# A change to a kernel

A Trainium2 kernel in Tile for eight cores. Each change is traced through the code before it is run; then its result is given, and at the end why.

## The inputs

From the reference program:

~~~python
D_MODEL = 1024
BATCH = 1
SEQ = 1024
DEPTH = 2
N_MIXERS = 2
N_LAYERS_A = (DEPTH + N_MIXERS - 1) // N_MIXERS
N_LAYERS_B = DEPTH // N_MIXERS
LRU_WIDTH = D_MODEL
LRU_HEADS = 4
LRU_HEAD_DIM = LRU_WIDTH // LRU_HEADS
CONV_WIDTH = 4
LRU_C = 8.0
MIN_RAD = 0.9
MAX_RAD = 0.999
POOL_WINDOWS = (2, 4, 8, 16)
POOL_GROUPS = len(POOL_WINDOWS)
POOL_GROUP_DIM = D_MODEL // POOL_GROUPS
D_FF = 4 * D_MODEL
N_MOD = 6
EPS = 1e-6
kernel_name = "hybrid_rglru_multiscale_pool_adaln"
_drawn_inputs = setup_float32
def setup_float32(seed: int = 0) -> dict:
    key = jax.random.key(0)
    ks = jax.random.split(key, 26)
    f32 = jnp.float32
    nrm = lambda k, shape, s: (jax.random.normal(k, shape, f32) * s)
    d, w, hd, na, nb = D_MODEL, LRU_WIDTH, LRU_HEAD_DIM, N_LAYERS_A, N_LAYERS_B
    rad = jnp.sqrt(jax.random.uniform(ks[15], (na, w), f32, MIN_RAD ** 2, MAX_RAD ** 2))
    return {
        "x": nrm(ks[0], (BATCH, SEQ, d), 1.0),
        "c": nrm(ks[1], (BATCH, d), 1.0),
        "w_mod": nrm(ks[2], (DEPTH, d, N_MOD * d), 0.5 * d ** -0.5),
        "b_mod": nrm(ks[3], (DEPTH, N_MOD * d), 0.02),
        "norm_mix_g": 1.0 + nrm(ks[4], (DEPTH, d), 0.05),
        "norm_ffn_g": 1.0 + nrm(ks[5], (DEPTH, d), 0.05),
        "lru_w_y": nrm(ks[6], (na, d, w), d ** -0.5),
        "lru_b_y": nrm(ks[7], (na, w), 0.02),
        "lru_w_in": nrm(ks[8], (na, d, w), d ** -0.5),
        "lru_b_in": nrm(ks[9], (na, w), 0.02),
        "lru_conv_w": nrm(ks[10], (na, CONV_WIDTH, w), CONV_WIDTH ** -0.5),
        "lru_conv_b": nrm(ks[11], (na, w), 0.02),
        "lru_w_a": nrm(ks[12], (na, LRU_HEADS, hd, hd), hd ** -0.5),
        "lru_b_a": nrm(ks[13], (na, LRU_HEADS, hd), 0.02),
        "lru_w_x": nrm(ks[14], (na, LRU_HEADS, hd, hd), hd ** -0.5),
        "lru_b_x": nrm(ks[16], (na, LRU_HEADS, hd), 0.02),
        "lru_lambda": jnp.log(rad) - jnp.log1p(-rad),
        "lru_w_out": nrm(ks[17], (na, w, d), w ** -0.5),
        "lru_b_out": nrm(ks[18], (na, d), 0.02),
        "pool_w": nrm(ks[19], (nb, POOL_GROUPS, POOL_GROUP_DIM, POOL_GROUP_DIM), POOL_GROUP_DIM ** -0.5),
        "pool_scale": 1.0 + nrm(ks[20], (nb, d), 0.1),
        "ffn_w1": nrm(ks[21], (DEPTH, d, D_FF), d ** -0.5),
        "ffn_w2": nrm(ks[22], (DEPTH, D_FF, d), D_FF ** -0.5),
        "final_norm_g": 1.0 + nrm(ks[23], (d,), 0.05),
    }
def setup_float32(seed=0):
    import zlib
    import numpy as np
    out = dict(_drawn_inputs(seed))
    spreads = {}
    factors = {'norm_mix_g': 3.223,
     'lru_b_y': 8.0,
     'lru_b_in': 5.359,
     'lru_conv_b': 5.288,
     'lru_b_a': 8.0,
     'lru_b_x': 8.0,
     'lru_b_out': 8.0,
     'norm_ffn_g': 3.31,
     'pool_scale': 3.232}
    for name, (base, spread) in spreads.items():
        noise = np.random.default_rng([zlib.crc32(name.encode()), seed]).standard_normal(out[name].shape)
        drawn = base * np.exp(spread * noise) if base else spread * noise
        out[name] = __import__('jax').numpy.asarray(drawn.astype(out[name].dtype))
    for name, factor in factors.items():
        out[name] = (out[name] * factor).astype(out[name].dtype)
    return out
def setup_inputs():
    return {k: jnp.asarray(v).astype(jnp.bfloat16) for k, v in setup_float32(0).items()}
~~~

## The kernel

This version passes the check below. Parts that the changes do not touch are left out, as marked.

~~~python
import numpy as np
import ml_dtypes
from concourse import mybir
import concourse.bass as bass
from concourse.libnrt import get_dma_mask_from_physical, logical_to_physical_core_id, PhysicalAddress
F32 = mybir.dt.float32
BF = mybir.dt.bfloat16
ALU = mybir.AluOpType
ACT = mybir.ActivationFunctionType
EPS = 1e-6
WINS = (2, 4, 8, 16)
def input_shard_spec():
    h = "hbm"
    return {
        "lru_w_y": (None, None, h), "lru_w_in": (None, None, h),
        "lru_b_y": (None, h), "lru_b_in": (None, h),
        "lru_conv_w": (None, None, h), "lru_conv_b": (None, h),
        "lru_w_a": (None, h, None, None), "lru_w_x": (None, h, None, None),
        "lru_b_a": (None, h, None), "lru_b_x": (None, h, None),
        "lru_lambda": (None, h), "lru_w_out": (None, h, None),
        "ffn_w1": (None, None, h), "ffn_w2": (None, h, None),
    }
# ... lines 23 to 48 left out
def kernel(tc, ins, outs):
    nc = tc.nc
    out = outs[0]
    POOL = mybir.EngineType.Pool
    EO = {POOL, mybir.EngineType.PE, mybir.EngineType.Activation, mybir.EngineType.DVE}
# ... lines 54 to 61 left out
    with es:
# ... lines 63 to 68 left out
        V, S, G, PE = nc.vector, nc.scalar, nc.gpsimd, nc.tensor
        def mm(name="mm"):
            return pp.tile([128, 512], F32, name=name, tag="mm")
        def sm(name="sm"):
            return ps.tile([128, 512], F32, name=name, tag="sm")
        def T(shape, dt, name, tag=None):
            return cp.tile(shape, dt, name=name, tag=tag or name)
        SYNC = mybir.DependencyInfo(mybir.DependencyClass.Sync, mybir.DependencyReason.DATA)
        issued = []
        pace = [4]
        def load(dst, src):
            i = nc.sync.dma_start(out=dst, in_=src)
            if len(issued) >= pace[0]:
                tc.add_manual_dep(i.ins, issued[-pace[0]], SYNC, reason="load pacing")
            issued.append(i.ins.name)
            return i
        def load_split(dst, src, n):
            k = dst.shape[1] // n
            for i in range(n):
                load(dst[:, i * k:(i + 1) * k], src[:, i * k:(i + 1) * k])
# ... lines 89 to 97 left out
        dum = T([128, 1], F32, "dum")
        V.memset(dum[:], 1.0)
        ones = T([128, 128], BF, "ones")
        V.memset(ones[:], 1.0)
        def table(func):
            S.activation(dum[:], dum[:], func)
        lamr = T([4, 128], BF, "lamr")
        S.dma_start(out=lamr[:], in_=ins["lru_lambda"].rearrange("l (t p) -> (l t) p", p=128))
        crow = T([8, 128], BF, "crow")
        nc.sync.dma_start(out=crow[:], in_=ins["c"][0, :].rearrange("(t p) -> t p", p=128))
        wm1 = T([128, 8, 256], BF, "wm1")
        wmv = ins["w_mod"].rearrange("l (k p) e -> l p k e", p=128)
        for i in range(2):
            load(wm1[:, 4 * i:4 * i + 4, :], wmv[0, :, 4 * i:4 * i + 4, bass.ds(pid * 256, 256)])
        gmr = T([16, 128], BF, "gmr")
        nc.sync.dma_start(out=gmr[:], in_=ins["norm_mix_g"].rearrange("l (t p) -> (l t) p", p=128))
        xtt = T([128, 2, 1024], BF, "xtt")
        xt = [xtt[:, i] for i in range(2)]
# ... lines 116 to 122 left out
        cst = T([128, 32], F32, "cst")
        nc.sync.dma_start(out=cst[:], in_=cst_d[bass.ds(pid, 1), :, :].rearrange("r p c -> (r p) c"))
        prmA = T([24, 128], BF, "prmA")
        prmB = T([44, 128], BF, "prmB")
        def rows_load(tile, srcs):
            a = 0
            for n, src in srcs:
                G.dma_start(out=tile[a:a + n, :], in_=src)
                a += n
# ... lines 132 to 138 left out
        def load_w1(l, hfs=(0, 1)):
            if hfs[0] == 0:
                w1[l] = wp.tile([128, 8, 2048], BF, name=f"w1_{l}", tag="wff")
            v = ins["ffn_w1"][l].rearrange("(k p) f -> p k f", p=128)
            for hf in hfs:
                for i in range(8):
                    load(w1[l][:, i, hf * 1024:(hf + 1) * 1024], v[:, i, hf * 1024:(hf + 1) * 1024])
        def load_w2(l, lo, hi):
            if lo == 0:
                w2[l] = wp.tile([128, 16, 1024], BF, name=f"w2_{l}", tag="wff")
            v = ins["ffn_w2"][l].rearrange("(k p) f -> p k f", p=128)
            for i in range(lo, hi):
                load(w2[l][:, i:i + 1], v[:, i:i + 1])
        idb = T([128, 128], BF, "idb")
        V.tensor_copy(idb[:], idf[:])
        wps0 = [None]
        def warm(n):
            w_ = sm("warm")
            for i in range(n):
                PE.matmul(w_[:, 0:128], lhsT=ones[:], rhs=ones[:], start=True, stop=True)
        with tc.collective(replica_groups=[list(range(8))],
# ... lines 160 to 219 left out
            wmm = wp.tile([128, 8, 1280], BF, name="wmm", tag="wff")
# ... lines 221 to 248 left out
            def halo_tr():
                for d in range(8):
                    PE.transpose(hxb[:, d, :], xh[:, d * 128:(d + 1) * 128], idb[0:4, 0:4])
            def halo_st():
                for d in range(8):
                    PE.matmul(hsp[:, 0:4], lhsT=ones[:], rhs=hsq[:, d, :], start=d == 0, stop=d == 7)
# ... lines 255 to 260 left out
            def rt_tr(i):
                for d in range(8):
                    rtb = rts[d // 4][:].bitcast(BF).rearrange("p (a c) -> p a c", a=4)
                    PE.transpose(rtb[:, d % 4, i * 128:(i + 1) * 128], xt[i][:, d * 128:(d + 1) * 128], idb[:])
            rt_tr(0)
            halo_tr()
            S.copy(hxs[:], hxb)
            S.activation(hsq[:], hxb, ACT.Square)
            rt_tr(1)
            halo_st()
# ... lines 271 to 285 left out
            def ht_tr(i):
                for d in (0, 4, 1, 5, 2, 6, 3, 7):
                    PE.transpose(htb[d // 4][:, d % 4, i * 128:(i + 1) * 128], xn[i][:, d * 128:(d + 1) * 128], idb[:])
# ... lines 289 to 293 left out
            V.tensor_copy(gm[:], gmp[:].bitcast(BF)[:, 0:16])
            hxn = T([128, 8, 4], F32, "hxn")
            V.tensor_tensor(hxn[:], hxs[:], hst[:].unsqueeze(1).broadcast_to([128, 8, 4]), ALU.mult)
            dg = T([128, 16, 128], BF, "dg")
            def diag(q):
                V.tensor_scalar(dg[:, q, :], idb[:], PA[:, 4 + q:5 + q], None, ALU.mult)
            warm(14)
            mt1 = T([128, 16], F32, "mt1")
            V.tensor_copy(mt1[:].rearrange("p (r a) -> p r a", a=2), mtp[:, 0:16].rearrange("p (a r) -> p r a", a=2))
            A0 = T([128, 8], F32, "A0")
            V.scalar_tensor_tensor(out=A0[:], in0=mt1[:, 8:16], scalar=1.0, in1=gm[:, 0:8], op0=ALU.add, op1=ALU.mult)
            hT = T([128, 8, 260], BF, "hT")
            hx = T([128, 8, 4], F32, "hx")
# ... lines 307 to 314 left out
            PA = T([128, 24], F32, "PA")
# ... lines 316 to 318 left out
            for q in (0, 4, 8, 12, 1, 5, 9, 13):
                diag(q)
            xr = T([128, 4, 260], BF, "xr")
            for fp in range(2):
                xp = [mm("xin") for _ in range(2)]
                for ki, k in enumerate((0, 4, 1, 5, 2, 6, 3, 7)):
                    for a in range(2):
                        f = 2 * fp + a
                        PE.matmul(xp[a][:, 0:260], lhsT=win[:, k, f * 128:(f + 1) * 128], rhs=hT[:, k, :], start=ki == 0, stop=ki == 7)
                f = 2 * fp
                S.activation(xr[:, f, :], xp[0][:, 0:260], ACT.Identity, bias=PA[:, f:f + 1])
                V.tensor_scalar(xr[:, f + 1, :], xp[1][:, 0:260], PA[:, f + 1:f + 2], None, ALU.add)
                V.tensor_scalar(xr[:, f:f + 2, 0:4], xr[:, f:f + 2, 0:4], cst[:, 24:25], None, ALU.mult)
                if fp == 0:
                    ppb = sm("ppb")
                    PE.transpose(ppb[:].bitcast(BF)[:, 0:44], prmB[:], idb[0:44, 0:44])
                    PB = T([128, 44], F32, "PB")
                    V.tensor_copy(PB[:], ppb[:].bitcast(BF)[:, 0:44])
                    bah = T([128, 8], F32, "bah")
                    V.tensor_scalar(bah[:], PB[:, 0:8], 0.5, None, ALU.mult)
                    kps = sm("kps")
                    PE.transpose(kps[:, 0:4], ll[:], idf[0:4, 0:4])
                    k2 = T([128, 4], F32, "k2")
                    V.tensor_scalar(k2[:], kps[:, 0:4], 4.0, None, ALU.mult)
                    for q in (2, 6, 10, 14, 3, 7, 11, 15):
                        diag(q)
            ygp = []
            def wy_mm(f):
                p_ = mm("yg")
                for k in range(8):
                    PE.matmul(p_[:, 0:256], lhsT=wy[:, k, f * 128:(f + 1) * 128], rhs=hT[:, k, 4:260], start=k == 0, stop=k == 7)
                ygp.append(p_)
            xc = T([128, 4, 256], BF, "xc")
            def conv(f):
                p_ = mm("cv") if f < 2 else sm("cv2")
                for k in range(4):
                    PE.matmul(p_[:, 0:256], lhsT=dg[:, k * 4 + f, :], rhs=xr[:, f, 1 + k:257 + k], start=k == 0, stop=k == 3)
                V.tensor_scalar(xc[:, f, :], p_[:, 0:256], PA[:, 20 + f:21 + f], None, ALU.add)
# ... lines 357 to 359 left out
            av = thr
            tl = T([128, 4, 256], F32, "tl")
            uu = thi
            snd = T([128, 8], F32, "snd")
            def gate(f):
                hh, jt = f // 2, f % 2
                p_ = mm("gate")
                for g, w in enumerate((wa, wx)):
                    for it in range(2):
                        PE.matmul(p_[:, g * 256:g * 256 + 256], lhsT=w[:, 2 * hh + it, jt * 128:(jt + 1) * 128],
                                  rhs=xc[:, 2 * hh + it, :], start=it == 0, stop=it == 1)
                S.activation(thr[:, f, :], p_[:, 0:256], ACT.Tanh, bias=bah[:, f:f + 1], scale=0.5, accum_out=thsum[:, f:f + 1])
                S.activation(thi[:, f, :], p_[:, 256:512], ACT.Tanh, bias=bah[:, 4 + f:5 + f], scale=0.5)
            def gate_v(f):
                V.tensor_scalar(thr[:, f, :], thr[:, f, :], 1.0, k2[:, f:f + 1], ALU.add, ALU.mult)
                V.scalar_tensor_tensor(out=uu[:, f, :], in0=thi[:, f, :], scalar=1.0, in1=xc[:, f, :], op0=ALU.add, op1=ALU.mult)
            def head(hh):
                hs_ = slice(2 * hh, 2 * hh + 2)
                S.activation(tl[:, hs_, :], thr[:, hs_, :], ACT.Tanh, scale=-0.5)
                S.activation(av[:, hs_, :], thr[:, hs_, :], ACT.Exp)
            def head_u(hh):
                hs_ = slice(2 * hh, 2 * hh + 2)
                V.scalar_tensor_tensor(out=uu[:, hs_, :], in0=av[:, hs_, :], scalar=1.0, in1=uu[:, hs_, :], op0=ALU.add, op1=ALU.mult)
            for f in range(3):
                conv(f)
            gate(0)
            conv(3)
            gate_v(0)
            gate(1)
            gate_v(1)
            gate(2)
            gate_v(2)
            head(0)
            gate(3)
            gate_v(3)
            head(1)
# ... lines 396 to 401 left out
            P_ = T([128, 4, 256], BF, "P_", tag="xn1")
            def prods(f):
                V.tensor_tensor_scan(P_[:, f, :], av[:, f, :], zcol[:].broadcast_to([128, 256]), 1.0, ALU.mult, ALU.add)
# ... lines 405 to 408 left out
            def mod_mm(q0, n):
                mp = sm("mp")
                for q in range(n):
                    for k in range(8):
                        PE.matmul(mp[:, q:q + 1], lhsT=wmm[:, k, (q0 + q) * 128:(q0 + q + 1) * 128], rhs=condT[:, k:k + 1], start=k == 0, stop=k == 7)
                return mp
            def mod_rows(q0, n, bias, rows, sem, mp):
                if q0 == 0:
                    ms = T([128, n], F32, f"ms{q0}")
                    V.tensor_copy(ms[:], mp[:, 0:n])
                    prods(1)
                else:
                    ms = mp
                mt = sm("mt")
# ... lines 423 to 427 left out
            for hh in range(2):
                S.activation(tl[:, 2 * hh:2 * hh + 2, :], tl[:, 2 * hh:2 * hh + 2, :], ACT.Sqrt)
            mod_rows(0, 4, bm2, rows2, sems[2], mod_mm(0, 4))
            warm(46)
            G.tensor_tensor(uu[:, 1, :], uu[:, 1, :], tl[:, 1, :], ALU.mult)
            G.tensor_tensor(uu[:, 3, :], uu[:, 3, :], tl[:, 3, :], ALU.mult)
            V.tensor_tensor(uu[:, 0, :], uu[:, 0, :], tl[:, 0, :], ALU.mult)
            G.tensor_tensor(uu[:, 2, :], uu[:, 2, :], tl[:, 2, :], ALU.mult)
            for f in (0, 1, 3, 2):
                V.tensor_tensor_scan(tl[:, f, :], av[:, f, :], uu[:, f, :], 0.0, ALU.mult, ALU.add)
            V.tensor_copy(snd[:, 4:8].unsqueeze(2), tl[:, :, 255:256])
            pt = sm("pt")
            PE.transpose(pt[0:8, 0:128], snd[:], idf[:])
            prow = T([8, 128], F32, "prow")
            gl = T([128, 4, 256], BF, "gl", tag="gl")
            for f in range(4):
                S.activation(gl[:, f, :], ygp[f][:, 0:256], ACT.Gelu_apprx_tanh, bias=PB[:, 8 + f:9 + f])
            V.tensor_copy(prow[:], pt[0:8, 0:128])
            V.tensor_tensor(tl[:, 0, :], tl[:, 0, :], gl[:, 0, :], ALU.mult)
            inc = cc.remote_dma_broadcast_einops(pfx[:], prow[:], remote_sem=sems[1], repeat="R q p -> S (R q) p")
            cc.wait_inc(sems[1], inc, acquire=[pfx[:]])
            prods(2)
            prods(3)
            for f in range(4):
                G.tensor_tensor(P_[:, f, :], P_[:, f, :], gl[:, f, :], ALU.mult)
                if f == 0:
                    G.tensor_tensor(tl[:, 1, :], tl[:, 1, :], gl[:, 1, :], ALU.mult)
            table(ACT.Sqrt)
            qr_f = T([128, 8, 256], BF, "qr_f", tag="xtt")
            qr_l = T([128, 2, 1024], BF, "qr_l", tag="wm1")
            zh = T([16, 1024], BF, "zh")
            ev = T([128, 8, 1024], BF, "ev", tag="ev")
            mp2 = sm("mp2")
            PE.transpose(mp2[:, 0:32], rows2[:], idf[0:32, 0:32])
            warm(20)
            mt2 = T([128, 32], F32, "mt2")
            V.tensor_copy(mt2[:], mp2[:, 0:32])
# ... lines 465 to 467 left out
            def ffn_mod(l, sc, sh):
                V.scalar_tensor_tensor(out=Af[l][:], in0=sc, scalar=1.0, in1=PB[:, 12 + 8 * l:20 + 8 * l], op0=ALU.add, op1=ALU.mult)
                V.tensor_copy(shb[l][:], sh)
            ffn_mod(0, scf0, shf0)
            gbo = T([128, 8], F32, "gbo")
            V.scalar_tensor_tensor(out=gbo[:], in0=gtm0, scalar=0.5, in1=PB[:, 28:36], op0=ALU.mult, op1=ALU.mult)
            gth = T([128, 8], F32, "gth")
            V.tensor_scalar(gth[:], gtm0, 0.5, None, ALU.mult)
            for f in range(2, 4):
                V.tensor_tensor(tl[:, f, :], tl[:, f, :], gl[:, f, :], ALU.mult)
            for i in range(4):
                G.memset(ev[:, 2 * i:2 * i + 2, :].bitcast(F32), 0.0)
            G.memset(qr_l[:].bitcast(F32), 0.0)
            pb = sm("pb")
            PE.transpose(pb[:, 0:64], pfx[:], idf[0:64, 0:64])
            warm(16)
            pbv = pb[:, 0:64].rearrange("p (r q) -> p q r", q=8)
            Am = T([128, 4, 8], F32, "Am")
            Em = T([128, 4, 8], F32, "Em")
            def cb(a, b):
                return cst[:, a:b].unsqueeze(1).broadcast_to([128, 4, 8])
# ... lines 489 to 492 left out
            V.tensor_tensor_scan(hin[:].rearrange("p q r -> p (q r)"), Am[:].rearrange("p q r -> p (q r)"),
                                 Em[:].rearrange("p q r -> p (q r)"), 0.0, ALU.mult, ALU.add)
            yv = T([128, 4, 256], BF, "yv", tag="xn0")
            def yvf(f):
                V.scalar_tensor_tensor(out=yv[:, f, :], in0=P_[:, f, :], scalar=hin[:, f, 7:8], in1=tl[:, f, :], op0=ALU.mult, op1=ALU.add)
            for f in range(4):
                yvf(f)
            loc = [sems[7]]
            def sibling(arm, dst, src, sem):
                peer = int(arm) ^ 1
                pa = PhysicalAddress.from_phys(peer)
                mask = get_dma_mask_from_physical(int(arm), peer)
                cc.remote_dma(dst, src, remote_sem=sem, local_sem=loc[0], pid=pa.pnc, routing_id=pa.rid, dma_engine_mask=mask)
            def pair_send(dst, src, sem):
                for arm in tc.SwitchCoreId([POOL], n=128):
                    sibling(arm, dst, src, sem)
                cc.wait_inc(sem, 16, acquire=[dst])
# ... lines 510 to 514 left out
            def wop(d):
                o = (d % 4) // 2 * 256
                return wps[2 * (d // 4) + d % 2][:, o:o + 256]
            for fs_, ds_ in (((0,), range(8)), ((1,), range(8)), *(((2, 3), (d,)) for d in range(8))):
              for d in ds_:
                for f in fs_:
                    PE.matmul(wop(d), lhsT=wout[:, f, d * 128:(d + 1) * 128],
                              rhs=yv[:, f, :], start=(f == 0 and d % 4 < 2), stop=f == 3, skip_group_check=True)
            x1 = T([128, 8, 256], F32, "x1")
            def qmd(d):
                src = wop(d)
                if d % 2 == 0:
                    return S.activation(qm[:, d, :], src, ACT.Identity, scale=gth[:, d:d + 1], bias=gbo[:, d:d + 1])
                else:
                    return V.tensor_scalar(qm[:, d, :], src, gth[:, d:d + 1], gbo[:, d:d + 1], ALU.mult, ALU.add)
            for i in range(4):
                qmd(2 * i)
                qlast = qmd(2 * i + 1)
# ... lines 533 to 538 left out
            S.copy(mp1[:], mp1p[:, 0:6])
            warm(16)
            V.tensor_copy(xA[:, :, 256:257], shb[0][:].unsqueeze(2))
            def norm_x(d, l):
                S.activation(xA[:, d, 0:256], x1[:, d, :], ACT.Copy, scale=Af[l][:, d:d + 1])
            def norm_sq(d, c=0):
                if d < 4:
                    G.tensor_tensor(sqb[:, d, c:256], x1[:, d, c:256], x1[:, d, c:256], ALU.mult)
                elif d < 6:
                    V.tensor_tensor(sqb[:, d, c:256], x1[:, d, c:256], x1[:, d, c:256], ALU.mult)
                else:
                    S.activation(sqb[:, d, c:256], x1[:, d, c:256], ACT.Square)
            us = T([128, 16, 256], BF, "us", tag="wout")
            cv = [T([128, 16], F32, f"cv{l}") for l in range(2)]
            mses = [None]
            def ffn_up(l, extra=None):
                s_ = rot.tile([128, 256], F32, name="s_", tag="s_", bufs=1)
                NG = 5
                grp = [mm("up") for _ in range(NG)]
                stp = sm("stp")
                def stat(k):
                    PE.matmul(stp[:, 0:256], lhsT=ones[:], rhs=sqb[:, k, :], start=k == 0, stop=k == 1)
                V.tensor_tensor(sqb[:, 0:2, :], sqb[:, 0:2, :], sqb[:, 2:4, :], ALU.add)
                V.tensor_tensor(sqb[:, 4:6, :], sqb[:, 4:6, :], sqb[:, 6:8, :], ALU.add)
                V.tensor_tensor(sqb[:, 0:2, :], sqb[:, 0:2, :], sqb[:, 4:6, :], ALU.add)
                pend = []
                def second():
                    while pend:
                        f, t_ = pend.pop()
                        if f % 2:
                            S.activation(t_[:], t_[:], ACT.Relu)
                            S.activation(us[:, f, :], t_[:], ACT.Square)
                        else:
                            V.scalar_tensor_tensor(out=us[:, f, :], in0=t_[:], scalar=0.0, in1=t_[:], op0=ALU.max, op1=ALU.mult)
                def evac(f, p_):
                    S.copy(cv[l][:, f:f + 1], p_[:, 256:257])
                    t_ = rot.tile([128, 256], BF, name="t_", tag="t_", bufs=3)
                    V.scalar_tensor_tensor(out=t_[:], in0=s_[:], scalar=cv[l][:, f:f + 1], in1=p_[:, 0:256], op0=ALU.mult, op1=ALU.add)
                    second()
                    pend.append((f, t_))
                for k in range(8):
                    for f in range(NG):
                        PE.matmul(grp[f][:, 0:257], lhsT=w1[l][:, k, f * 128:(f + 1) * 128], rhs=xA[:, k, 0:257], start=k == 0, stop=k == 7)
                    if k == 7:
                        stat(0)
                        stat(1)
                mse = rot.tile([128, 256], F32, name="mse", tag="mse", bufs=1)
                mses[0] = mse
                V.tensor_scalar(mse[:], stp[:, 0:256], 1.0 / 1024, EPS, ALU.mult, ALU.add)
                S.activation(s_[:], mse[:], ACT.Sqrt)
                for f in range(NG):
                    evac(f, grp[f])
                for f in range(NG, 16):
                    p_ = mm("up2")
                    for k in range(8):
                        PE.matmul(p_[:, 0:257], lhsT=w1[l][:, k, f * 128:(f + 1) * 128], rhs=xA[:, k, 0:257], start=k == 0, stop=k == 7)
                    evac(f, p_)
                    if extra is not None:
                        extra(f)
                second()
                return mse
        gbc = T([128, 1024], BF, "gbc", tag="xh")
        bandG = T([128, 4, 256], BF, "bandG", tag="xn1")
        bandA = T([128, 4, 256], BF, "bandA", tag="xn2")
        bfx = T([128, 4, 32], BF, "bfx")
        wpl = T([128, 8, 256], BF, "wpl")
        issued.append(qlast.ins.name)
        pace[0] = 1
        load_w2(0, 0, 1)
        pace[0] = 4
        load_w2(0, 1, 16)
        with tc.collective(replica_groups=[list(range(8))], shared_outs=[rows3[:], qr_f[:], qr_l[:], zh[:], ev[:]], sems=24) as cc1:
            cc = cc1
# ... lines 612 to 617 left out
                V.tensor_tensor(x1[:, d, :], x1[:, d, :], qr_m[d // 2][:, d % 2, :], ALU.add)
                norm_x(d, 0)
            load(gbc[:], ins["final_norm_g"][:].partition_broadcast(128))
            load(bandG[:], band_d[:, :, :])
            load(bfx[:], first_d[bass.ds(pid, 1), :, :, :].rearrange("r p g c -> (r p) g c"))
            load(wpl[:], ins["pool_w"][0].rearrange("g (i p) j -> p (g i) j", p=128))
            load_w1(1)
            for d in range(8):
                norm_sq(d)
            mt3 = T([128, 48], F32, "mt3")
            shm1, scm1, gtm1, shf1, scf1, gtf1 = (mt3[:, 8 * i:8 * i + 8] for i in range(6))
            A1 = T([128, 8], F32, "A1")
            gs1 = T([128, 8], F32, "gs1")
# ... lines 631 to 633 left out
            def layer1_mod(f):
# ... lines 635 to 643 left out
                V.tensor_tensor(g_lo[:], rows3[:], g_hi[:], ALU.subtract)
                V.scalar_tensor_tensor(out=A1[:], in0=scm1, scalar=1.0, in1=gm[:, 8:16], op0=ALU.add, op1=ALU.mult)
                V.tensor_tensor(gs1[:], gtm1, PB[:, 36:44], ALU.mult)
                G.tensor_copy(bandA[:], bandG[:])
                G.tensor_copy(bandA[:, :, 0:16], bfx[:, :, 0:16])
            mse = ffn_up(0, layer1_mod)
            load_w2(1, 0, 10)
            r2 = rot.tile([128, 256], F32, name="r2", tag="jk", bufs=1)
            V.reciprocal(r2[:], mse[:])
            qf = T([128, 8, 256], BF, "qf", tag="hT")
            xb2 = T([128, 8, 256], BF, "xb2", tag="dg")
            x2 = x1
            def arrive(ds):
                for d in ds:
                    V.tensor_tensor(xb2[:, d, :], x1[:, d, :], qr_f[:, d, :], ALU.add)
                    S.activation(sqb[:, d, :], xb2[:, d, :], ACT.Square)
            def arrive2(ds):
                for d in ds:
                    V.tensor_tensor(x2[:, d, :], x1[:, d, :], qr_f[:, d, :], ALU.add)
            pieces = ((0, 1), (2, 3), (4, 5), (6,), (7,))
            for i, ds in enumerate(pieces):
                p_ = mm("dn")
                for a, d in enumerate(ds):
                    for f in range(16):
                        PE.matmul(p_[:, a * 256:a * 256 + 256], lhsT=w2[0][:, f, d * 128:(d + 1) * 128],
                                  rhs=us[:, f, :], start=f == 0, stop=f == 15)
                sl = slice(ds[0], ds[-1] + 1)
                for a, d in enumerate(ds):
                    V.scalar_tensor_tensor(out=qf[:, d, :], in0=p_[:, a * 256:a * 256 + 256], scalar=gtf0[:, d:d + 1], in1=r2[:], op0=ALU.mult, op1=ALU.mult)
                pair_send(qr_f[:, sl, :], qf[:, sl, :], sf[i])
                for d in ds:
                    (V if i > 2 else G).tensor_tensor(x1[:, d, :], x1[:, d, :], qf[:, d, :], ALU.add)
                if i < 2:
                    for d in range(4 * i, 4 * i + 4):
                        S.activation(wpA[:, d, :], wpl[:, d, :], ACT.Copy, scale=A1[:, d:d + 1])
                if i:
                    if i < 4:
# ... lines 681 to 687 left out
            def zmm(g):
                for tt in range(2):
                    for i in range(2):
                        PE.matmul(zps[tt][g // 2][:, (g % 2) * 256:(g % 2) * 256 + 256], lhsT=xb2[:, 2 * g + i, tt * 128:(tt + 1) * 128],
                                  rhs=wpA[:, 2 * g + i, :], start=i == 0, stop=i == 1)
            zs = [T([128, 1024], BF, f"zs{tt}", tag=("xr", "xc")[tt]) for tt in range(2)]
            zmm(0)
            zmm(1)
            S.copy(zs[0][:, 0:512], zps[0][0][:])
            V.tensor_copy(zs[1][:, 0:512], zps[1][0][:])
            zmm(2)
            def sstm(ds):
                for d in ds:
                    for tt in range(2):
                        PE.matmul(sst[:, tt:tt + 1], lhsT=sqb[:, d, tt * 128:(tt + 1) * 128], rhs=ones[:, 0:1],
                                  start=d == 0 and tt == 0, stop=d == 7, skip_group_check=True)
            sstm(range(6))
            arrive((6,))
            S.copy(zs[0][:, 512:768], zps[0][1][:, 0:256])
            gtb = T([128, 1024], F32, "gtb", tag="tl")
            for half in range(2):
                gp = mm("gp")
                for t in range(4):
                    R = 40 + 4 * half + t
# ... lines 712 to 714 left out
            arrive((7,))
            V.tensor_copy(zs[1][:, 512:768], zps[1][1][:, 0:256])
            for d in range(4, 8):
                G.tensor_tensor(x2[:, d, :], x1[:, d, :], qr_f[:, d, :], ALU.add)
            sstm((6, 7))
            zmm(3)
            rst = T([128, 2], F32, "rst")
            V.tensor_scalar(rst[:], sst[:, 0:2], 1.0 / 1024, EPS, ALU.mult, ALU.add)
            S.activation(rst[:], rst[:], ACT.Sqrt)
            V.reciprocal(rst[:], rst[:])
            V.tensor_scalar(bandA[:], bandA[:], rst[:, 0:1], None, ALU.mult)
            V.tensor_scalar(bandG[:, :, 0:128], bandG[:, :, 0:128], rst[:, 1:2], None, ALU.mult)
            for tt in range(2):
                S.copy(zs[tt][:, 768:1024], zps[tt][1][:, 256:512])
            zhs = T([128, 1024], BF, "zhs", tag="gl")
            V.tensor_scalar(zhs[96:128, :], zs[1][96:128, :], rst[96:128, 1:2], None, ALU.mult)
            for half in range(2):
                S.copy(gtb[:, half * 512:(half + 1) * 512], gps[half][:])
            for arm in tc.SwitchCoreId([POOL], n=128):
                r = arm.logical % 8
                tgt = logical_to_physical_core_id(arm.logical - r + (r + 2) % 8, arm.node_id_4)
                pa = PhysicalAddress.from_phys(tgt)
                zmask = get_dma_mask_from_physical(int(arm), tgt)
                cc.remote_dma(zh[:], zhs[112:128, :], remote_sem=sz, local_sem=lz, pid=pa.pnc, routing_id=pa.rid, dma_engine_mask=zmask)
                cc.wait_inc(lz, bin(zmask).count("1"), acquire_for_writing=[zhs[112:128, :]])
                src = logical_to_physical_core_id(arm.logical - r + (r + 6) % 8, arm.node_id_4)
                cc.wait_inc(sz, bin(get_dma_mask_from_physical(src, int(arm))).count("1"), acquire=[zh[:]])
            x3 = x1
            pos = []
            for jp in range(4):
                p_ = mm("po")
                pos.append(p_)
                for tt in (0, 1):
                    for a in range(2):
                        jt = 2 * jp + a
                        js = slice(jt * 128, (jt + 1) * 128)
                        if tt:
                            PE.matmul(p_[:, a * 256 + 128:a * 256 + 256], lhsT=zs[1][:, js], rhs=bandG[:, jp, 0:128], start=False, stop=True, skip_group_check=True)
                        else:
                            PE.matmul(p_[:, a * 256:a * 256 + 256], lhsT=zs[0][:, js], rhs=bandA[:, jp, :], start=a == 0, stop=False, skip_group_check=True)
            V.tensor_copy(xA[:, :, 256:257], shb[1][:].unsqueeze(2))
            hp = sm("hp")
            for jt in range(8):
                PE.matmul(hp[:, jt * 16:jt * 16 + 16], lhsT=zh[:, jt * 128:(jt + 1) * 128], rhs=bfx[0:16, jt // 2, 16:32], start=True, stop=True, skip_group_check=True)
            warm(14)
            hq = T([128, 8, 16], F32, "hq")
            def edge(ds, v):
                return v[:, ds].unsqueeze(2).broadcast_to([128, 4, 16])
            for d in range(8):
                xi = V.scalar_tensor_tensor(out=x3[:, d, :], in0=pos[d // 2][:, (d % 2) * 256:(d % 2) * 256 + 256], scalar=gs1[:, d:d + 1], in1=x2[:, d, :], op0=ALU.mult, op1=ALU.add)
                if d == 5:
                    issued.append(xi.ins.name)
                S.activation(xA[:, d, 16:256], x3[:, d, 16:256], ACT.Copy, scale=Af[1][:, d:d + 1])
                if d % 4 == 3:
                    ds = slice(d - 3, d + 1)
                    if d == 3:
                        V.tensor_tensor(hq[:], hp[:, 0:128].rearrange("p (d c) -> p d c", c=16), gs1[:].unsqueeze(2).broadcast_to([128, 8, 16]), ALU.mult)
                    V.tensor_tensor(x3[:, ds, 0:16], x3[:, ds, 0:16], hq[:, ds], ALU.add)
                    V.tensor_tensor(xA[:, ds, 0:16], x3[:, ds, 0:16], edge(ds, Af[1]), ALU.mult)
                    if d == 3:
                        G.tensor_tensor(sqb[:, ds, 0:16], x3[:, ds, 0:16], x3[:, ds, 0:16], ALU.mult)
                        for e in range(4):
                            norm_sq(e, 16)
                    else:
                        V.tensor_tensor(sqb[:, ds, 0:16], x3[:, ds, 0:16], x3[:, ds, 0:16], ALU.mult)
            for d in range(4, 8):
                norm_sq(d, 16)
            pace[0] = 1
            load_w2(1, 10, 11)
            pace[0] = 4
            load_w2(1, 11, 16)
            x3b = T([128, 8, 256], BF, "x3b", tag="hT")
            xtm = T([128, 2, 1024], BF, "xtm", tag="wax")
            rt1 = T([128, 2], F32, "rt1")
            def token_major(f):
                if f == 5:
                    st = sm("st")
                    for tt in range(2):
                        PE.transpose(st[:, tt:tt + 1], mses[0][0:1, tt * 128:(tt + 1) * 128], idf[0:1, 0:1])
                    V.reciprocal(rt1[:], st[:, 0:2])
                    for d in range(8):
                        S.activation(x3b[:, d, :], x3[:, d, :], ACT.Copy)
                if f in (9, 10):
                    tt = f - 9
                    tp = sm("tp")
                    tpb = tp[:].bitcast(BF)
                    for d in range(8):
                        PE.transpose(tpb[:, d * 128:(d + 1) * 128], x3b[:, d, tt * 128:(tt + 1) * 128], idb[:])
                    S.copy(xtm[:, tt, :], tpb[:])
            ffn_up(1, token_major)
            q1 = T([128, 2, 1024], BF, "q1", tag="hT")
            x4 = [T([128, 1024], F32, "x4a", tag="xTb"), T([128, 1024], F32, "x4b", tag="dg")]
            fo = T([128, 2, 1024], BF, "fo", tag="xtt")
            fs = T([128, 2, 4], F32, "fs")
            fr = T([128, 2], F32, "fr")
            ov = out[0].rearrange("(r p) d -> p r d", p=128)
            V.memset(fs[:], 0.0)
            loc[0] = lq
            parts = ((0, 0, 512), (0, 512, 512), (1, 0, 512), (1, 512, 256), (1, 768, 256))
            def down(i):
                tt, c0, n = parts[i]
                sl = slice(c0, c0 + n)
                p_ = mm("dn1")
                for f in range(16):
                    PE.matmul(p_[:, 0:n], lhsT=us[:, f, tt * 128:(tt + 1) * 128], rhs=w2[1][:, f, sl], start=f == 0, stop=f == 15)
                V.scalar_tensor_tensor(out=q1[:, tt, sl], in0=p_[:, 0:n], scalar=rt1[:, tt:tt + 1], in1=gtb[:, sl], op0=ALU.mult, op1=ALU.mult)
                for arm in tc.SwitchCoreId([POOL], n=128):
                    pr = slice(64, 128) if arm.logical % 2 == 0 else slice(0, 64)
                    sibling(arm, qr_l[pr, tt, sl], q1[pr, tt, sl], sl_[i])
                cc.wait_inc(sl_[i], 16, acquire=[qr_l[:, tt, sl]])
            def own(i):
                tt, c0, n = parts[i]
                sl = slice(c0, c0 + n)
                V.tensor_tensor(x4[tt][:, sl], xtm[:, tt, sl], q1[:, tt, sl], ALU.add)
            def recv(i):
                tt, c0, n = parts[i]
                for e in range(c0, c0 + n, 256):
                    esl = slice(e, e + 256)
                    V.tensor_tensor(x4[tt][:, esl], x4[tt][:, esl], qr_l[:, tt, esl], ALU.add)
                    jk = T([128, 256], BF, "jkk", tag="cs")
                    if i == 4:
                        V.scalar_tensor_tensor(out=jk[:], in0=x4[tt][:, esl], scalar=1.0, in1=x4[tt][:, esl], op0=ALU.mult, op1=ALU.mult, accum_out=fs[:, tt, e // 256:e // 256 + 1])
                    else:
                        S.activation(jk[:], x4[tt][:, esl], ACT.Square, accum_out=fs[:, tt, e // 256:e // 256 + 1])
            def premul(tt, half):
                hsl = slice(half * 512, half * 512 + 512)
                G.tensor_tensor(x4[tt][:, hsl], x4[tt][:, hsl], gbc[:, hsl], ALU.mult)
            def rstd(tt):
                V.reduce_sum(fr[:, tt:tt + 1], fs[:, tt, :], axis=mybir.AxisListType.X)
                S.activation(fr[:, tt:tt + 1], fr[:, tt:tt + 1], ACT.Sqrt, scale=1.0 / 1024, bias=epst[:])
                V.reciprocal(fr[:, tt:tt + 1], fr[:, tt:tt + 1])
            def scaled(tt, half):
                hsl = slice(half * 512, half * 512 + 512)
                S.activation(fo[:, tt, hsl], x4[tt][:, hsl], ACT.Copy, scale=fr[:, tt:tt + 1])
            def gather(tt):
                for arm in tc.SwitchCoreId([POOL], n=128):
                    r = arm.logical % 8
                    phys = [logical_to_physical_core_id(arm.logical - r + q, arm.node_id_4) for q in range(8)]
                    pa = PhysicalAddress.from_phys(phys[0])
                    j, h = r // 2, r % 2
                    pr = slice(64 * h, 64 * h + 64)
                    if r:
                        mask = get_dma_mask_from_physical(int(arm), phys[0])
                        cc.remote_dma(ev[pr, 2 * j + tt, :], fo[pr, tt, :], remote_sem=sg[4 * tt + j], local_sem=lg, pid=pa.pnc, routing_id=pa.rid, dma_engine_mask=mask)
                        if tt:
                            cc.wait_inc(lg, 2 * bin(mask).count("1"), acquire_for_writing=[fo[pr, :, :]])
                    else:
                        for q in range(4):
                            n = sum(bin(get_dma_mask_from_physical(phys[2 * q + e], int(arm))).count("1") for e in range(2) if 2 * q + e)
                            cc.wait_inc(sg[4 * tt + q], n, acquire=[ev[:, 2 * q + tt, :]])
                with tc.If(pid == 0):
                    nc.sync.dma_start(out=ov[0:64, tt, :], in_=fo[0:64, tt, :])
                    nc.sync.dma_start(out=ov[64:128, tt, :], in_=ev[64:128, tt, :])
                    for q in range(1, 4):
                        nc.sync.dma_start(out=ov[:, 2 * q + tt, :], in_=ev[:, 2 * q + tt, :])
            down(0)
            own(0)
            down(1)
            recv(0)
            premul(0, 0)
            own(1)
            down(2)
            recv(1)
            premul(0, 1)
            own(2)
            rstd(0)
            scaled(0, 0)
            scaled(0, 1)
            down(3)
            own(3)
            down(4)
            cc.wait_inc(lq, 16 * len(parts), acquire_for_writing=[q1[:]])
            gather(0)
            recv(2)
            premul(1, 0)
            own(4)
            recv(3)
            recv(4)
            rstd(1)
            scaled(1, 0)
            V.scalar_tensor_tensor(out=fo[:, 1, 512:1024], in0=x4[1][:, 512:1024], scalar=fr[:, 1:2], in1=gbc[:, 512:1024], op0=ALU.mult, op1=ALU.mult)
            gather(1)
~~~

## The check

Each version is built for the chip and then run in the instruction-level simulator with its race detector on. The run must end, and the outputs must be finite and agree with the reference within bounds. A version can fail by a data race, a semaphore race, a deadlock, NaN or inf, wrong values, a read of memory that it has not written, or a refusal by the build. The simulator fills memory that was never written with NaN and refuses most reads of bytes that still belong to an earlier tile. Tile gives a tile its slot at its first write; tiles of one tag take their slots in the order in which the code first writes them, while other ready work may be reordered; a deadlock over slots is found when the kernel is built.

## Change 1, to the kernel above

~~~diff
--- before.py
+++ after.py
@@ -101,10 +101,10 @@
         V.memset(ones[:], 1.0)
         def table(func):
             S.activation(dum[:], dum[:], func)
+        crow = T([8, 128], BF, "crow")
+        S.dma_start(out=crow[:], in_=ins["c"][0, :].rearrange("(t p) -> t p", p=128))
         lamr = T([4, 128], BF, "lamr")
         S.dma_start(out=lamr[:], in_=ins["lru_lambda"].rearrange("l (t p) -> (l t) p", p=128))
-        crow = T([8, 128], BF, "crow")
-        nc.sync.dma_start(out=crow[:], in_=ins["c"][0, :].rearrange("(t p) -> t p", p=128))
         wm1 = T([128, 8, 256], BF, "wm1")
         wmv = ins["w_mod"].rearrange("l (k p) e -> l p k e", p=128)
         for i in range(2):
@@ -297,7 +297,7 @@
             dg = T([128, 16, 128], BF, "dg")
             def diag(q):
                 V.tensor_scalar(dg[:, q, :], idb[:], PA[:, 4 + q:5 + q], None, ALU.mult)
-            warm(14)
+            warm(8)
             mt1 = T([128, 16], F32, "mt1")
             V.tensor_copy(mt1[:].rearrange("p (r a) -> p r a", a=2), mtp[:, 0:16].rearrange("p (a r) -> p r a", a=2))
             A0 = T([128, 8], F32, "A0")
@@ -326,6 +326,9 @@
                         f = 2 * fp + a
                         PE.matmul(xp[a][:, 0:260], lhsT=win[:, k, f * 128:(f + 1) * 128], rhs=hT[:, k, :], start=ki == 0, stop=ki == 7)
                 f = 2 * fp
+                if fp == 0:
+                    for q in (2, 6, 10, 14, 3, 7, 11, 15):
+                        diag(q)
                 S.activation(xr[:, f, :], xp[0][:, 0:260], ACT.Identity, bias=PA[:, f:f + 1])
                 V.tensor_scalar(xr[:, f + 1, :], xp[1][:, 0:260], PA[:, f + 1:f + 2], None, ALU.add)
                 V.tensor_scalar(xr[:, f:f + 2, 0:4], xr[:, f:f + 2, 0:4], cst[:, 24:25], None, ALU.mult)
@@ -340,8 +343,6 @@
                     PE.transpose(kps[:, 0:4], ll[:], idf[0:4, 0:4])
                     k2 = T([128, 4], F32, "k2")
                     V.tensor_scalar(k2[:], kps[:, 0:4], 4.0, None, ALU.mult)
-                    for q in (2, 6, 10, 14, 3, 7, 11, 15):
-                        diag(q)
             ygp = []
             def wy_mm(f):
                 p_ = mm("yg")
@@ -383,9 +384,9 @@
             for f in range(3):
                 conv(f)
             gate(0)
-            conv(3)
             gate_v(0)
             gate(1)
+            conv(3)
             gate_v(1)
             gate(2)
             gate_v(2)
@@ -473,8 +474,7 @@
             V.scalar_tensor_tensor(out=gbo[:], in0=gtm0, scalar=0.5, in1=PB[:, 28:36], op0=ALU.mult, op1=ALU.mult)
             gth = T([128, 8], F32, "gth")
             V.tensor_scalar(gth[:], gtm0, 0.5, None, ALU.mult)
-            for f in range(2, 4):
-                V.tensor_tensor(tl[:, f, :], tl[:, f, :], gl[:, f, :], ALU.mult)
+            V.tensor_tensor(tl[:, 2, :], tl[:, 2, :], gl[:, 2, :], ALU.mult)
             for i in range(4):
                 G.memset(ev[:, 2 * i:2 * i + 2, :].bitcast(F32), 0.0)
             G.memset(qr_l[:].bitcast(F32), 0.0)
@@ -496,6 +496,8 @@
             def yvf(f):
                 V.scalar_tensor_tensor(out=yv[:, f, :], in0=P_[:, f, :], scalar=hin[:, f, 7:8], in1=tl[:, f, :], op0=ALU.mult, op1=ALU.add)
             for f in range(4):
+                if f == 2:
+                    V.tensor_tensor(tl[:, 3, :], tl[:, 3, :], gl[:, 3, :], ALU.mult)
                 yvf(f)
             loc = [sems[7]]
             def sibling(arm, dst, src, sem):
@@ -523,7 +525,7 @@
             x1 = T([128, 8, 256], F32, "x1")
             def qmd(d):
                 src = wop(d)
-                if d % 2 == 0:
+                if d % 2 == 0 or d == 7:
                     return S.activation(qm[:, d, :], src, ACT.Identity, scale=gth[:, d:d + 1], bias=gbo[:, d:d + 1])
                 else:
                     return V.tensor_scalar(qm[:, d, :], src, gth[:, d:d + 1], gbo[:, d:d + 1], ALU.mult, ALU.add)
@@ -579,7 +581,7 @@
                 for k in range(8):
                     for f in range(NG):
                         PE.matmul(grp[f][:, 0:257], lhsT=w1[l][:, k, f * 128:(f + 1) * 128], rhs=xA[:, k, 0:257], start=k == 0, stop=k == 7)
-                    if k == 7:
+                    if k == 6:
                         stat(0)
                         stat(1)
                 mse = rot.tile([128, 256], F32, name="mse", tag="mse", bufs=1)
@@ -621,6 +623,7 @@
             load(bandG[:], band_d[:, :, :])
             load(bfx[:], first_d[bass.ds(pid, 1), :, :, :].rearrange("r p g c -> (r p) g c"))
             load(wpl[:], ins["pool_w"][0].rearrange("g (i p) j -> p (g i) j", p=128))
+            pace[0] = 3
             load_w1(1)
             for d in range(8):
                 norm_sq(d)
@@ -647,7 +650,6 @@
                 G.tensor_copy(bandA[:], bandG[:])
                 G.tensor_copy(bandA[:, :, 0:16], bfx[:, :, 0:16])
             mse = ffn_up(0, layer1_mod)
-            load_w2(1, 0, 10)
             r2 = rot.tile([128, 256], F32, name="r2", tag="jk", bufs=1)
             V.reciprocal(r2[:], mse[:])
             qf = T([128, 8, 256], BF, "qf", tag="hT")
@@ -723,11 +725,11 @@
             S.activation(rst[:], rst[:], ACT.Sqrt)
             V.reciprocal(rst[:], rst[:])
             V.tensor_scalar(bandA[:], bandA[:], rst[:, 0:1], None, ALU.mult)
-            V.tensor_scalar(bandG[:, :, 0:128], bandG[:, :, 0:128], rst[:, 1:2], None, ALU.mult)
             for tt in range(2):
                 S.copy(zs[tt][:, 768:1024], zps[tt][1][:, 256:512])
             zhs = T([128, 1024], BF, "zhs", tag="gl")
             V.tensor_scalar(zhs[96:128, :], zs[1][96:128, :], rst[96:128, 1:2], None, ALU.mult)
+            V.tensor_scalar(bandG[:, :, 0:128], bandG[:, :, 0:128], rst[:, 1:2], None, ALU.mult)
             for half in range(2):
                 S.copy(gtb[:, half * 512:(half + 1) * 512], gps[half][:])
             for arm in tc.SwitchCoreId([POOL], n=128):
@@ -780,10 +782,12 @@
             for d in range(4, 8):
                 norm_sq(d, 16)
             pace[0] = 1
-            load_w2(1, 10, 11)
+            load_w2(1, 0, 1)
             pace[0] = 4
-            load_w2(1, 11, 16)
+            load_w2(1, 1, 16)
             x3b = T([128, 8, 256], BF, "x3b", tag="hT")
+            for d in range(8):
+                S.activation(x3b[:, d, :], x3[:, d, :], ACT.Copy)
             xtm = T([128, 2, 1024], BF, "xtm", tag="wax")
             rt1 = T([128, 2], F32, "rt1")
             def token_major(f):
@@ -792,8 +796,6 @@
                     for tt in range(2):
                         PE.transpose(st[:, tt:tt + 1], mses[0][0:1, tt * 128:(tt + 1) * 128], idf[0:1, 0:1])
                     V.reciprocal(rt1[:], st[:, 0:2])
-                    for d in range(8):
-                        S.activation(x3b[:, d, :], x3[:, d, :], ACT.Copy)
                 if f in (9, 10):
                     tt = f - 9
                     tp = sm("tp")
@@ -810,7 +812,7 @@
             ov = out[0].rearrange("(r p) d -> p r d", p=128)
             V.memset(fs[:], 0.0)
             loc[0] = lq
-            parts = ((0, 0, 512), (0, 512, 512), (1, 0, 512), (1, 512, 256), (1, 768, 256))
+            parts = ((0, 0, 512), (0, 512, 512), (1, 0, 512), (1, 512, 384), (1, 896, 128))
             def down(i):
                 tt, c0, n = parts[i]
                 sl = slice(c0, c0 + n)
@@ -828,14 +830,13 @@
                 V.tensor_tensor(x4[tt][:, sl], xtm[:, tt, sl], q1[:, tt, sl], ALU.add)
             def recv(i):
                 tt, c0, n = parts[i]
-                for e in range(c0, c0 + n, 256):
-                    esl = slice(e, e + 256)
-                    V.tensor_tensor(x4[tt][:, esl], x4[tt][:, esl], qr_l[:, tt, esl], ALU.add)
-                    jk = T([128, 256], BF, "jkk", tag="cs")
-                    if i == 4:
-                        V.scalar_tensor_tensor(out=jk[:], in0=x4[tt][:, esl], scalar=1.0, in1=x4[tt][:, esl], op0=ALU.mult, op1=ALU.mult, accum_out=fs[:, tt, e // 256:e // 256 + 1])
-                    else:
-                        S.activation(jk[:], x4[tt][:, esl], ACT.Square, accum_out=fs[:, tt, e // 256:e // 256 + 1])
+                sl = slice(c0, c0 + n)
+                V.tensor_tensor(x4[tt][:, sl], x4[tt][:, sl], qr_l[:, tt, sl], ALU.add)
+                jk = T([128, 512], BF, "jkk", tag="gl")
+                if i == 4:
+                    V.scalar_tensor_tensor(out=jk[:, 0:n], in0=x4[tt][:, sl], scalar=1.0, in1=x4[tt][:, sl], op0=ALU.mult, op1=ALU.mult, accum_out=fs[:, tt, i % 2 * 2 + i // 4:i % 2 * 2 + i // 4 + 1])
+                else:
+                    S.activation(jk[:, 0:n], x4[tt][:, sl], ACT.Square, accum_out=fs[:, tt, i % 2 * 2:i % 2 * 2 + 1])
             def premul(tt, half):
                 hsl = slice(half * 512, half * 512 + 512)
                 G.tensor_tensor(x4[tt][:, hsl], x4[tt][:, hsl], gbc[:, hsl], ALU.mult)
@@ -873,22 +874,22 @@
             recv(0)
             premul(0, 0)
             own(1)
-            down(2)
             recv(1)
             premul(0, 1)
-            own(2)
             rstd(0)
             scaled(0, 0)
             scaled(0, 1)
+            gather(0)
+            down(2)
+            own(2)
             down(3)
             own(3)
+            recv(2)
+            recv(3)
             down(4)
             cc.wait_inc(lq, 16 * len(parts), acquire_for_writing=[q1[:]])
-            gather(0)
-            recv(2)
             premul(1, 0)
             own(4)
-            recv(3)
             recv(4)
             rstd(1)
             scaled(1, 0)
~~~

### Trace

1. The hunks in order.
   - `crow` is created before `lamr`, and its DMA moves from the sync queue to the scalar queue.
   - `warm(14)` becomes `warm(8)` (one `sm` bank).
   - `diag` for q = 2, 6, 10, 14, 3, 7, 11, 15 runs right after the fp = 0 matmuls instead of after `k2`; it touches `dg`, `PA`, `idb`.
   - `conv(3)` moves behind `gate(1)`; it touches `xc[:, 3]`, an `sm` bank and the `mm` slots.
   - The `tl[:, 3]` by `gl[:, 3]` product moves to just before `yvf(2)`.
   - `qmd(7)` moves from the vector to the scalar engine; it reads bank `wps[3]`.
   - `stat` runs after k = 6; it touches `stp` and `sqb`.
   - `pace[0] = 3` is set before `load_w1(1)`.
   - `load_w2(1, 0, 10)` goes; all 16 slices load after the layer-1 mixer (tag `wff`).
   - The `bandG` scaling moves behind `zhs`.
   - The `x3b` copies (tag `hT`) move ahead of `ffn_up(1)`.
   - `parts` 3 and 4 become 384 and 128 columns.
   - `recv` handles a whole part, with `jk` under tag `gl` and new `fs` columns.
   - `gather(0)` moves ahead of `down(2)`, with the receives reordered.

2. Start and diagonals. Both engines are legal for a plain load, and no printed line between the old and new `crow` positions reads it. The removed sync DMA was not appended to `issued`, so load pacing is unaffected. The `diag` calls read `PA[:, 4 + q:5 + q]`; `PA = T([128, 24], F32, "PA")` and an earlier loop of `diag` calls stand before the fp loop. Does a `conv` meet an unwritten diagonal? `conv(2)` reads q = 2, 6, 10, 14 and `conv(3)` reads 3, 7, 11, 15; all are written at fp = 0. Fewer warm matmuls alter only PE time.

3. `conv(3)` order. `gate(1)` has hh = 0, so it reads `xc` 0 and 1. `gate(2)` has hh = 1 and reads `xc` 2 and 3, and `conv(3)` still precedes it. Could slots lock? `conv(3)` takes an `sm` bank, freed by vector readers of earlier `sm` tiles. `gate(1)` takes an `mm` bank freed by the `xr` evacuations at fp = 0. On the vector queue `gate_v(0)` now precedes `conv(3)`'s evacuation; it needs only `gate(0)`, `k2` and `xc[:, 0]`. None of these depends on `conv(3)`, so no cycle forms.

4. The `tl[:, 3]` product. `yvf(2)` reads `tl[:, 2]`, multiplied earlier by the kept line. At f = 2 the product for slice 3 is written, and `yvf(3)` reads it in the next trip. `snd[:, 4:8]` was copied from `tl` long before, so the carry still sees the unmultiplied scan. Each slice is multiplied exactly once: slice 0 on vector, 1 on gpsimd, 2 and 3 here.

5. `qmd(7)`. `wop(7)` has o = (7 % 4) // 2 * 256 = 256 and bank `wps[2 + 1]`; `wop(5)` is the same bank at o = 0. Is there a bank collision, vector on d = 5 and scalar on d = 7? The Trainium skill says two different engines on one bank and quadrant collide even when both only read. Tile, however, serializes any same-bank pair of two engines within a tensor, and both slices belong to one `wps[3]` tile. The value is the same affine expression, scale `gth` and bias `gbo`. `qlast` is now a scalar instruction; its `.ins.name` feeds `issued`, and the even branch already returned that kind of object. The send lines after it are left out, but they read `qm` as a tracked tile.

6. `stat` at k = 6. The sums `sqb[:, 0:2]` are formed on vector before the loop in program order. PE now waits for them before the k = 7 matmuls. Does any square need a k = 7 matmul of the same call? `norm_sq` reads `x1`/`x3`, finished beforehand, so no cycle. `stp` is its own bank with start at k = 0 and stop at 1; the five `grp` chains sit in other banks, so its start clears no bits of theirs.

7. Loads. With pace 3 the first `load_w1(1)` DMA depends on `issued[-3]`, the `bandG` load; it exists and precedes. The order of first writes under `wff` stays w1_1, then w2_1. `xi` of d = 5 is appended, then `load_w2(1, 0, 1)` at pace 1 depends on `issued[-1]` = `xi`. At pace 4 the next ones depend on the last w1 loads, then on `xi`, then on earlier slices. `lo == 0` creates the tile `w2[1]` at that first call, so the later `load_w2(1, 1, 16)` finds it. Together they write slices 0 to 15. First reader: `down(0)`, after `ffn_up(1)`. `xi` needs the mixer matmuls, `x2` and `gs1`, none of which reads `w2[1]`; no cycle.

8. `bandG`. The scaled half is read by the `pos` matmuls with `rhs=bandG[:, jp, 0:128]`, still later. `zhs` reads `zs[1]` and `rst`, not `bandG`.

9. `x3b`. In the printed lines tag `hT` is written in order `hT`, `qf`, `x3b`, `q1`, unchanged. Is `qf` still being sent when `x3b` is first written? Any local-semaphore wait for `qf` is not printed and may lie in the left-out part of the piece loop. Between the new and old positions stand only `xtm`, `rt1` and `ffn_up` lines, none of them a wait that frees `qf`, so the move skips none. `x3` is final there: the edge add `x3[:, ds, 0:16]` for d = 3 and d = 7 precedes. The f = 9 and 10 transposes read it later, and `q1` follows them.

10. Parts and `recv`. Columns for tt = 1: 0–511, 512–895, 896–1023; complete, with 384 fp32 within one bank. The `fs` columns: i = 0 gives (0, 0); i = 1 gives (0, 2); i = 2 gives (1, 0); i = 3 gives (1, 2); i = 4 gives 0 + 1, (1, 1). All are distinct, and the rest stay zero from `V.memset(fs[:], 0.0)`, so `rstd` sums correctly. `jk` is 512 bf16 = 1024 bytes in a tag that already holds 2048. Does it overwrite `zhs` in flight? `cc.wait_inc(lz, ..., acquire_for_writing=[zhs[112:128, :]])` orders that.

11. Arithmetic order at the tail. tt = 0: `own(0)`, `recv(0)`, `premul(0, 0)`, `own(1)`, `recv(1)`, `premul(0, 1)`, `rstd(0)`, both `scaled`. The squares precede each multiplication by `gbc`. tt = 1: `own(2)`, `own(3)`, `recv(2)`, `recv(3)`, `premul(1, 0)`, `own(4)`, `recv(4)`. The last half takes `gbc` in the final `scalar_tensor_tensor`. Each `own` writes `x4` before its `recv` reads it, and each `recv` follows its `cc.wait_inc(sl_[i], 16, ...)`.

12. Does early `gather(0)` deadlock? Core 0's gpsimd waits on `sg[0..3]` for the other cores' first half before sending part 2. Those cores need parts 0 and 1 from their siblings; core 1 gets them from core 0, sent by `down(0)` and `down(1)` earlier in the order. No core needs part 2 to finish `gather(0)`. Semaphores: `sg[4 * tt + j]` differ per tt. `lg` is waited on once, at tt = 1, for both sends. `lq` is still waited on for 16 * 5 = 80 after all five sends, and `gather` adds nothing to it. `fo[:, 0]` is not rewritten while being sent; later writes touch `fo[:, 1]`. The output DMAs read only `ev` slots acquired for that tt, and `fo[0:64, 0]`.

13. Weighing. No certain or possible fault was found. The riskiest new access is the early `gather(0)` with gpsimd blocking on core 0, closed by `down(0)` and `down(1)` preceding it and by separate `sg[4 * tt + j]`. Next is `qmd(7)` sharing a bank with `qmd(5)`, closed by Tile's same-bank serialization. The forecast is that the version should pass, with residual doubt over left-out lines.

Verdict before the run: it passes the check (chance of passing: 87 in 100).

### Result

The version passed the check.

## Why change 1 passed

A near version read memory that it had not written, or went out of bounds:

~~~text
concourse.bass_interp.WorkerFailure: Worker process crashed during simulation: 1 (exit code 1), 2 (exit code 1), 7 (exit code 1), 8 (exit code 1)
Worker 1 raised RuntimeError: Attempt to read data for sbuf tensor zs1_2586 (id: 141) accessed memory that's potentially conflicting with
- xc_478 (line 75, id: 70)
(The other workers' errors are in this exception's `raised`, and on stderr.)
~~~

From that version to this one:

~~~diff
--- before.py
+++ after.py
@@ -726,9 +726,9 @@
             V.reciprocal(rst[:], rst[:])
             V.tensor_scalar(bandA[:], bandA[:], rst[:, 0:1], None, ALU.mult)
+            for tt in range(2):
+                S.copy(zs[tt][:, 768:1024], zps[tt][1][:, 256:512])
             zhs = T([128, 1024], BF, "zhs", tag="gl")
             V.tensor_scalar(zhs[96:128, :], zs[1][96:128, :], rst[96:128, 1:2], None, ALU.mult)
             V.tensor_scalar(bandG[:, :, 0:128], bandG[:, :, 0:128], rst[:, 1:2], None, ALU.mult)
-            for tt in range(2):
-                S.copy(zs[tt][:, 768:1024], zps[tt][1][:, 256:512])
             for half in range(2):
                 S.copy(gtb[:, half * 512:(half + 1) * 512], gps[half][:])
~~~

The version holds at `zhs`. `V.tensor_scalar(zhs[96:128, :], zs[1][96:128, :], ...)` reads all 1024 columns of `zs[1]`. Columns 0 to 511 come from `V.tensor_copy(zs[1][:, 0:512], ...)`, 512 to 767 from the next `V.tensor_copy`, and 768 to 1023 only from `S.copy(zs[tt][:, 768:1024], zps[tt][1][:, 256:512])`. In this version that loop stands before the `zhs` line, so the read depends on a write already traced and waits for it.

In the near version the loop stands after `zhs`. The read then precedes, in program order, the only write of the last 256 columns. `zs[1]` takes tag `"xc"`, so those bytes still belong to `xc`. The message says so: reading `zs1_2586` met memory conflicting with `xc_478`. The deciding rule, that the simulator refuses most reads of bytes that still belong to an earlier tile, comes from the stated check, and the message shows that this vector read is one of them; the dependence on earlier accesses in code order is Tile's.

This change moves the `bandG` scaling across `zhs`; that scaling feeds the later `rhs=bandG[:, jp, 0:128]` and not `zhs`.

The early `gather(0)` also holds: its waits only declare counts, and the stores of `ev` wait for them.

On a chip. No chip run of this version is shown, and a pass in the simulator leaves that open.

The trace in hindsight. The forecast was right. Step 8 touched the deciding place with "`zhs` reads `zs[1]` and `rst`, not `bandG`", but did not check that columns 768 to 1023 were written first. Step 12 is false: "Core 0's gpsimd waits on `sg[0..3]`"; `cc.wait_inc` without blocking executes nothing there, and later reads and writes of the acquired `ev` slices wait. Step 13 repeats it with "gpsimd blocking on core 0". Step 1 is false where it says that `conv(3)` touches "the `mm` slots": `p_ = mm("cv") if f < 2 else sm("cv2")` gives it an `sm` bank only, as step 3 says. Step 9 and step 5 rested partly on left-out lines. The pass settles step 3's slot question and step 9's `qf` doubt for the simulator.

To carry over. When a change reorders lines around a read of a whole tile that was filled in column pieces, check that every piece's write still stands before that read, above all where the tile's tag reuses an older tile's slot.
